# A change to a kernel

A Trainium2 kernel in raw Bass. Each change is traced through the code before it is run; then its result is given, and at the end why.

## The inputs

From the reference program:

~~~python
D_MODEL = 1024
BATCH = 1
SEQ = 512
DEPTH = 1
GRID_W = 64
ATT_HEADS = 8
ATT_KV_HEADS = 2
ATT_HEAD_DIM = 64
ATT_WIDTH = ATT_HEADS * ATT_HEAD_DIM
ATT_KV_WIDTH = ATT_KV_HEADS * ATT_HEAD_DIM
ROPE_AXIS_DIM = ATT_HEAD_DIM // 2
ROPE_THETA = 10000.0
Q_BLOCK = 128
HG_HEADS = 4
HG_F_DIM = 128
HG_I_DIM = 128
HG_F_WIDTH = HG_HEADS * HG_F_DIM
HG_WIDTH = HG_HEADS * HG_I_DIM
HG_CHUNK = 64
MIN_FORGET = 1e-6
N_BRANCHES = 2
N_EXPERTS = 16
EC_CAPACITY_FACTOR = 2
EXPERT_FF = 2048
NORM_EPS = 1e-6
IN_SPLITS = (ATT_WIDTH, ATT_KV_WIDTH, ATT_KV_WIDTH,
             HG_F_WIDTH, HG_F_WIDTH, HG_F_WIDTH,
             HG_WIDTH, HG_WIDTH,
             N_BRANCHES * D_MODEL)
IN_WIDTH = sum(IN_SPLITS)
D_MIX = D_MODEL
C_CONV = D_MIX // 2
C_POOL = D_MIX - C_CONV
CONV_HEADS = 8
CONV_WIDTH = 31
POOL_WINDOWS = (2, 4, 8, 16)
N_POOL_GROUPS = len(POOL_WINDOWS)
POOL_GROUP = C_POOL // N_POOL_GROUPS
D_IN = 2 * C_CONV + C_POOL
RMS_EPS = 1e-6
LN_EPS = 1e-5
def setup_inputs(seed=0):
    out = dict(first_inputs(seed))
    for name, value in second_inputs(seed + 1).items():
        if name != "x":
            out[name + "_2"] = value
    return out
def setup_inputs(seed=0):
    import zlib
    import numpy as np
    out = dict(_drawn_inputs(seed))
    spreads = {}
    factors = {'ada_b': 4.084,
     'norm_mix_w': 8.0,
     'norm_ffn_w': 7.7,
     'q_norm_w': 8.0,
     'k_norm_w': 8.0,
     'hg_norm_w': 8.0,
     'b_in_2': 57.424,
     'b_dw_2': 115.526,
     'ln_b_2': 200.0,
     'g_mix_2': 8.0,
     'ln_g_2': 64.0,
     's_pool_2': 8.0,
     'g_ffn_2': 8.0}
    for name, (base, spread) in spreads.items():
        noise = np.random.default_rng([zlib.crc32(name.encode()), seed]).standard_normal(out[name].shape)
        drawn = base * np.exp(spread * noise) if base else spread * noise
        out[name] = __import__('jax').numpy.asarray(drawn.astype(out[name].dtype))
    for name, factor in factors.items():
        out[name] = (out[name] * factor).astype(out[name].dtype)
    return out
~~~

## The kernel

This version passes the check below. Parts that the changes do not touch are left out, as marked.

~~~python
from contextlib import ExitStack
import numpy as np
import concourse.bass as bass
from concourse import mybir
F32 = mybir.dt.float32
F32R = mybir.dt.float32r
U32 = mybir.dt.uint32
ALU = mybir.AluOpType
ACT = mybir.ActivationFunctionType
AX = mybir.AxisListType.X
S, D, TC = 512, 1024, 4
BASE = 16512
KD = D // 128
NE, CAP, FF = 16, 64, 2048
LEVELS = (1, 2, 4, 8, 16, 32, 64)
NL = len(LEVELS)
WIN = (2, 4, 8, 16)
# ... lines 18 to 26 stand in the diff
VEC = {}
_o = 0
for _n, _w in (("nmw", 8), ("nfw", 8), ("qn", 1), ("kn", 1), ("lb", 8), ("hgw", 1), ("bin", 12), ("wdw", 124),
               ("bdw", 4), ("lng", 4), ("lnb", 4), ("spool", 4), ("gmix", 8), ("gffn", 8), ("c", 8),
               ("wr", 128), ("wpool", 512)):
# ... lines 32 to 38 stand in the diff
AR = 52992
O_CST, O_VEC, O_SMALL = 0, NCST, NCST + NVEC
GATE1, GATE2 = HEAD - 2048, HEAD - 1024
HT = WORK
QQ, KK = HT + 4096, HT + 6144
TTA, TTB = KK + 2048, KK + 4096
Q0 = TTB + 1024
PT = Q0 + 1024
VP = PT + 4096
QT = VP + 1024
KDUP = QT + 2048
VA = KDUP + 1024
PB = VA + 512
PTA = PB + 1536
OATT = PTA + 2048
OHG = OATT + 2048
SGH = OHG + 2048
TMP = SGH + 1024
HGT = TMP + 2048
KC = HGT + 1024
assert KC + 1024 <= AR
X0, XS = QQ, PT
ACC, ADAB = TMP, PTA
MG, ACC2 = QQ, TTA
ACC1 = GATE1
X = QT
XS2, H2T = HT, HT + 4096
AFFT, WKT = X + 4096, X + 4608
# ... lines 67 to 76 stand in the diff
YC = CV + 2048
TP = YC + 2048
DG = TP + 2048
assert DG + 31 * 128 <= X
PSB = X + 4096
YP = PSB + 2048 + 64
PLT = [YP + 2048, YP + 2048 + 544]
XS3, XS4 = U, XNT
HIDO = WORK
TQ = HIDO + FT * 512
XHO = TQ + 2048
assert XHO + 4096 <= X
WO = X + 4096
XLO = WO + 8192
assert XLO + 4096 <= AR
def ring_plan():
    keys = [("ada", k) for k in range(8)]
    for pr in range(2):
        keys += [("hq", pr), ("hf", pr, 0), ("hf", pr, 1), ("hv", pr), ("hg", pr)]
        if pr == 0:
            keys += [("at", n) for n in range(3)]
    slots = [i % 6 for i in range(len(keys))]
    bg = [("bg", h, br) for h in range(2) for br in range(2)]
    ada = lambda i: [(("ada", 8 + 2 * i), 4), (("ada", 9 + 2 * i), 5)]
    more = [(bg[0], 0)] + ada(0) + [(bg[1], 1), (bg[2], 2)] + ada(1) + [(bg[3], 0)] + ada(2)
    rest = [("cb", 0), ("cb", 1), ("c0", 2), ("c1", 2), ("cb", 2), ("c0", 3), ("c1", 3), ("cb", 3)]
    for i, key in enumerate(rest):
        more += [(key, (1, 2, 0)[i % 3])] + (ada(3 + i) if i < 5 else [])
    more += [(("wo", n), (3, 4, 5, 0)[n]) for n in range(4)]
    keys += [key for key, _ in more]
    slots += [slot for _, slot in more]
    ex = []
    for e in range(NE):
# ... lines 110 to 117 stand in the diff
    uses, plan = {}, {}
    before = {}
    for key, s in zip(keys, slots):
        uses[s] = uses.get(s, 0) + (2 if key[0] == "cb" else 1)
        plan[key] = (s, uses[s], before.get(s))
        before[s] = key
    return plan
def weave(*gens, until=None):
    gens = [g if isinstance(g, tuple) else (g, 1) for g in gens]
    while gens:
        for g in list(gens):
            for _ in range(g[1]):
                try:
                    next(g[0])
                except StopIteration:
                    gens.remove(g)
                    if g[0] is until:
                        return
                    break
def seq(*gens):
    for g in gens:
        yield from g
class Own:
    def __init__(self, e, sem):
        self.e, self.sem, self.n = e, sem, 0
    def __call__(self, ins):
        ins.then_inc(self.sem, 1)
        self.n += 1
        self.e.wait_ge(self.sem, self.n)
SEMS = (
    "l_vec l_cst l_x l_ab l_gf l_out "
    "own_act own_dve p_zero a_c d_lb0 a_lb d_ada "
    "r_a r_d sc1 t_pe t_d t_a ac_pe "
    "hp_pe hp_sg hp_sn hp_v hp_q hp_f gt_pe gt_s gt_d "
    "lv_pe lv_dg lv_kc lv_st lv_cp lv_c128 lv_c256 lv_sq lv_ln lv_rs lv_o1 lv_og "
    "ap_pe ap_sq ap_n ap_ln ap_rs ap_w ap_r ap_s ap_c ap_q ap_k ap_v ap_va "
    "at_s at_m at_e at_p at_t at_c at_av at_o bg_pe bg_a "
    "mg_ga mg_gb mg_pa mg_pb mg_sa mg_sb mg_a mg_b mg_m ar_pe ar_a ad_d "
    "wo_pe wo_t wo_x rt_pe rt_e rt_d "
    "x_g x_oh x_xa x_xd x_ow x_ot x_oc x_gu x_sl x_hd x_ht x_hc x_dn x_ym x_cb x_ca "
    "pads dg i2_pe gl_sg gl_u cv_pe cv_a cv_d pw_in pw_o po_pe po_y mu_pe dv sqv vr_pe ln_a y_d y_a "
    "o2_pe o2_x sx_h sx_l fs_h fs_l fs_p ff_pe ff_s ff_m hs_h hs_l dn_pe dn_e fin_x fin_a fin_o"
).split()
def build(nc, t, out):
    with ExitStack() as ctx:
        parts = []
        for name, start, end in (("stay", 0, HEAD), ("ring", HEAD, WORK), ("work", WORK, AR)):
            parts.append((start, end, nc.alloc_sbuf_tensor_at(name, [128, end - start], F32, offset=BASE + 4 * start)))
        PS = ctx.enter_context(nc.psum_tensor("ps", [128, 8, 512], F32))
        s = {n: ctx.enter_context(nc.semaphore(n)) for n in SEMS}
        ring = [ctx.enter_context(nc.semaphore(f"r{i}")) for i in range(len(SLOT))]
        plan = ring_plan()
        got = {key: (ring[slot], 16 * use) for key, (slot, use, _) in plan.items()}
        def area(rows, o, n):
            for start, end, tensor in parts:
                if start <= o < end:
                    assert o + n <= end
                    return tensor[rows, o - start:o - start + n]
        def at(o, n):
            return area(slice(0, 128), o, n)
        def rows(a, b, o, n):
            return area(slice(a, b), o, n)
        def raw(o, dims):
            b = at(o, 1)
            return bass.AP(b.tensor, b.offset, [b.ap[0]] + [list(d) for d in dims])
        def raw_ps(bk, o, dims):
            b = PS[:, bk, o:o + 1]
            return bass.AP(b.tensor, b.offset, [b.ap[0]] + [list(d) for d in dims])
        def bank(b, n=512, o=0):
            return PS[:, b, o:o + n]
        def cst(n):
            return at(O_CST + CST[n][0], CST[n][1])
        def vec(n):
            return at(O_VEC + VEC[n][0], VEC[n][1])
        def vcol(n, i):
            return at(O_VEC + VEC[n][0] + i, 1)
        small_top = [O_SMALL]
# ... lines 195 to 201 stand in the diff
        def flat(key):
            return at(SLOT[plan[key][0]], W)
        def part(name, o, n, dtype=F32R):
            return nc.alloc_sbuf_tensor_at(name, [128, n], dtype, offset=BASE + 4 * o)
        ident, ones, tri, iota = cst("ident"), cst("ones"), cst("tri"), cst("iota")
        one_row = rows(0, 1, O_CST + CST["ones"][0], 128)
        XH, XL = part("xh", XHO, 4096), part("xl", XLO, 4096)
        WH = [part(f"wh{i}", WO + 4096 * i, 2048) for i in range(2)]
        WL = [part(f"wl{i}", WO + 4096 * i + 2048, 2048) for i in range(2)]
        hidf = part("hidf", HIDO, FT * 512, F32)
        csg, cact = small(8), small(8)
        lbe, lbr, lbs, lbv, oml = small(8), small(8), small(8), small(8), small(8)
        st1, st2, st3, st4, fin = small(8), small(8), small(8), small(8), small(8)
        sh1, sc1, sh2, sc2 = small(8), small(8), small(8), small(8)
        ast = small(32)
        lg, aff, rst, m8, mskT, posf = small(64), small(64), small(16), small(8), small(64), small(64)
        xv = t["x"].rearrange("b (c p) d -> p (b c) d", p=128)
        ov = out.rearrange("b (c p) d -> p (b c) d", p=128)
        hTk = lambda k: at(HT + 512 * k, 512)
        hT_lhs = lambda k, tc: at(HT + 512 * k + 128 * tc, 128)
        xn = lambda k: at(XNT + 512 * k, 512)
        r3 = lambda o: at(o, 64).rearrange("p (c e) -> p c e", c=4)
        r16 = lambda o: raw(o, [(1, 4), (0, 16)])
        diag = lambda hh: raw(PT + 2048 * hh, [(640, 4), (1, 128)])
        def rooms(x, kept=SLOT[3]):
            return kept + 512 * x if x < 4 else TMP + 512 * (x - 4)
        def lv_use(pr, u):
            return (2, 3, 6, 7)[u % 4] if pr == 0 else u % 2
        def lv_free(pr, u):
            if u < 2:
                return s["lv_dg"], 2 * pr + u + 1
            if u < 16:
                return s["lv_cp"], 14 * pr + u - 1
            if u < 18:
                return s["lv_c128"], 2 * pr + u - 15
            if u < 22:
                return s["lv_c256"], 4 * pr + u - 17
            return (s["lv_o1"], 2 * pr + (u - 20) // 2) if u % 2 == 0 else (s["lv_ln"], 2 * pr + (u - 21) // 2)
        def col(w, n):
            return w[:, n * 256:(n + 1) * 256].rearrange("(k p) n -> p k n", p=128)
        w_in, w2c = t["w_in"], t["w_in_2"]
        def source(key):
            kind = key[0]
            if kind == "ada":
                j, k = key[1] // 8, key[1] % 8
                return t["ada_w"][k * 128:(k + 1) * 128, j * 2048:(j + 1) * 2048]
            if kind in ("hq", "hv", "hg"):
                return col(w_in, {"hq": 3, "hv": 9, "hg": 11}[kind] + key[1])
            if kind == "hf":
                return col(w_in, 5 + 2 * key[2] + key[1])
            if kind == "at":
                return col(w_in, key[1])
            if kind == "bg":
                return col(w_in, 13 + 4 * key[2] + key[1])
            if kind in ("c0", "c1"):
                return col(w_in, (13 if kind == "c0" else 17) + key[1])
            if kind in ("wo", "o2"):
                return col(t["w_out" if kind == "wo" else "w_out_2"], key[1])
            if kind in ("eg", "eu"):
                return t["w_exp_gate" if kind == "eg" else "w_exp_up"][key[1], key[2] * 128:(key[2] + 1) * 128, :]
            if kind == "ed":
                return t["w_exp_down"][key[1], key[2] * 256:(key[2] + 1) * 256, :].rearrange("(k p) n -> p k n", p=128)
            if kind == "i2":
                return col(w2c, key[1])
            f = key[1]
            if f < 22:
                return col(t["w_up_2" if f % 2 else "w_gate_2"], f // 2)
            n = f - 22
            return t["w_down_2"][n * 256:(n + 1) * 256, :].rearrange("(k p) n -> p k n", p=128)
        def rooms_of(key):
            kind = key[0]
            if kind in ("ada", "eg", "eu"):
                return flat(key)
            if kind == "ed" or (kind == "ff" and key[1] >= 22):
                return piece(key, 2)
            return piece(key, 8)
        I2 = {3: 3, 1: 4, 2: 7, 0: 8, 5: 10, 4: 12}
        def last_reader(key):
            kind = key[0]
            if kind == "ada":
                return s["d_ada"], key[1] + 1
            if kind in ("hq", "hf", "hv"):
                return s["hp_pe"], 8 * key[1] + {"hq": 2, "hv": 8}.get(kind, 4 + 2 * key[-1])
            if kind == "hg":
                return s["gt_pe"], 2 * key[1] + 2
            if kind == "at":
                return (s["ap_pe"], 2 * key[1] + 2) if key[1] < 2 else (s["ap_v"], 1)
            if kind == "bg":
                return s["bg_pe"], 4 * key[1] + 2 * key[2] + 2
            if kind == "c0":
                return s["mg_ga"], 2 * key[1] - 2
            if kind == "c1":
                return s["mg_gb"], 2 * key[1] - 2
            if kind == "cb":
                return s["mg_pb"], 2 * key[1] + 2
            if kind == "wo":
                return s["wo_pe"], 5 + key[1]
            if kind == "eg":
                return s["x_gu"], 16 * key[1] + 2 * key[2] + 1
            if kind == "eu":
                return s["x_gu"], 16 * key[1] + 2 * key[2] + 2
            if kind == "ed":
                return s["x_dn"], 8 * key[1] + key[2] + 1
            if kind == "i2":
                return s["i2_pe"], I2[key[1]]
            if kind == "o2":
                return s["o2_pe"], 5 + key[1]
            return (s["fs_p"], 1) if key[1] == 0 else (s["fs_l"], key[1])
        def turned_k(i, k):
            return s["t_d" if k % 2 == 0 else "t_a"], 4 * i - 4 + k // 2 + 1
        def turns(i, k):
            return s["t_pe"], 8 * i - 8 + k + 1
        def normed(i, c):
            return s["r_d"], 4 * i - 4 + c + 1
        def rooted(i, c):
            return s["r_a"], 4 * i - 4 + c + 1
        block = ctx.enter_context(nc.Block())
        @block.sync
        def _(e):
            for key, (slot, _, before) in plan.items():
                if before is not None:
                    e.wait_ge(*last_reader(before))
# ... lines 324 to 336 stand in the diff
                        e.wait_ge(s["wo_pe"], 8)
                        e.wait_ge(s["rt_pe"], 1)
                if key[0] == "cb":
                    for i, n in enumerate(("w_branch_att", "w_branch_hg")):
                        src = t[n][:, 256 * key[1]:256 * key[1] + 256].rearrange("(k p) n -> p k n", p=128)
                        e.dma_start(piece(key)[:, 4 * i:4 * i + 4, :], src).then_inc(ring[slot], 16)
                else:
                    e.dma_start(rooms_of(key), source(key)).then_inc(ring[slot], 16)
        @block.tensor
        def _(e):
            def dense_T(bk, key, j, rhs, nk=8, off=0, each=None):
                for k in range(nk):
                    if each is not None:
                        each(k)
                    i = e.matmul(bank(bk), piece(key)[:, off + k, 128 * j:128 * j + 128], rhs(k), start=(k == 0), stop=(k == nk - 1))
                return i
            def dense_tok(bk, key, tc, n, lhs, o=0, c0=0):
                for k in range(8):
                    i = e.matmul(bank(bk, n, o), lhs(k, tc), piece(key)[:, k, c0:c0 + n], start=(k == 0), stop=(k == 7))
                return i
            def ada_cols(acc, half, bk, o, bias):
                for i in range(8):
                    n = half * 1024 + 128 * i
                    p = e.matmul(bank(bk, 1, o + i), at(acc + n, 128), ones[:, 0:1], start=True, stop=not bias)
                    if bias:
                        p = e.matmul(bank(bk, 1, o + i), rows(0, 1, ADAB + n, 128), rows(0, 1, O_CST + CST["ones"][0], 1),
                                     start=False, stop=True)
                return p
            def turn(xs, banks, ready, free, done, behind=None):
                for k in range(KD):
                    bk = banks[k % 4]
                    for c in range(TC):
                        if k == 0:
                            e.wait_ge(*ready(c))
                        if c == 0:
                            free(k)
                        i = e.transpose(bank(bk, 128, 128 * c), at(xs + 1024 * c + 128 * k, 128), ident)
                    i.then_inc(done, 1)
                    if behind is not None:
                        behind(k)
            e.wait_ge(s["d_ada"], 8)
            e.wait_ge(s["l_cst"], 16)
            ada_cols(ACC, 0, 7, 0, False)
            ada_cols(ACC, 1, 7, 8, False).then_inc(s["ac_pe"], 1)
            def t1_free(k):
                if k >= 4:
                    e.wait_ge(*turned_k(1, k - 4))
            turn(XS, [0, 1, 2, 3], lambda c: normed(1, c), t1_free, s["t_pe"])
            def hT_ready(k):
                e.wait_ge(*turned_k(1, k))
            def hg_proj(pr):
                for g in range(8):
                    bk = g % 2
                    if g < 2 and pr == 1:
                        e.wait_ge(*((s["ap_w"], 5), (s["ap_va"], 1))[g])
                    elif g in (2, 3):
                        e.wait_ge(s["hp_q"], 2 * pr + g - 1)
                    elif g >= 4:
                        e.wait_ge(s["hp_sn"], 4 * pr + g - 3)
                    if g < 6:
                        key = ("hq", pr) if g < 2 else ("hf", pr, g // 2 - 1)
                        if g % 2 == 0:
                            e.wait_ge(*got[key])
                        if g < 2 and pr == 0:
                            e.wait_ge(*turned_k(1, 4 + g))
                        dense_T(bk, key, g % 2, hTk, each=hT_ready if (pr, g) == (0, 0) else None).then_inc(s["hp_pe"], 1)
                    else:
                        key, h = ("hv", pr), g - 6
                        if h == 0:
                            e.wait_ge(*got[key])
                        for tc in (2 * h, 2 * h + 1):
                            p = dense_tok(bk, key, tc, 256, hT_lhs, 256 * (tc % 2))
                        p.then_inc(s["hp_pe"], 1)
                    yield
            def hg_gate(pr, banks):
                key = ("hg", pr)
                for j in range(2):
                    if j == 0:
                        e.wait_ge(*got[key])
                    if pr == 0:
                        e.wait_ge(s["hp_v"], j + 1)
                    elif j == 0:
# ... lines 419 to 423 left out
            def head_norm(i):
# ... lines 425 to 429 left out
                e.matmul(bank(4), cst("bo64"), at(TMP + 1024 * (i % 2), 512), start=True, stop=True).then_inc(s["ap_n"], 1)
# ... lines 431 to 433 left out
                e.matmul(bank(5), cst("rot"), at(TMP + 1024 * (i % 2) + 512, 512), start=True, stop=True).then_inc(s["ap_r"], 1)
# ... lines 435 to 454 left out
            def lv_bank(pr, u):
# ... lines 456 to 458 left out
                elif pr == 0:
                    if u < 2:
                        e.wait_ge(*turned_k(1, 6 + u))
                    elif u == 3:
# ... lines 463 to 514 left out
            def hg_out(pr):
                for hh in range(2):
# ... lines 517 to 529 left out
                    e.matmul(bank(bk2), cst("o128"), at(HGT, 512), start=True, stop=True).then_inc(s["lv_pe"], 1)
# ... lines 531 to 544 left out
            def attention():
# ... lines 546 to 560 left out
                def turn_p(n):
# ... lines 562 to 566 left out
                    for jc in range(TC):
                        p = e.transpose(bank(6, 128, 128 * jc), at(PB + 512 * (n % 3) + 128 * jc, 128), ident)
# ... lines 569 to 599 left out
            def ada_row(acc, n, bk):
                e.matmul(bank(bk), ones, at(acc + n, 512), start=True, stop=False)
                e.matmul(bank(bk), one_row, rows(0, 1, ADAB + n, 512), start=False, stop=True).then_inc(s["ar_pe"], 1)
            for d in range(8):
                half, j = d // 2, d % 2
                b0 = 4 * (d % 2)
                if d >= 4:
# ... lines 607 to 612 left out
                    elif d == 5:
# ... lines 614 to 636 left out
                elif d == 1:
# ... lines 638 to 645 left out
                elif d >= 2:
# ... lines 647 to 653 left out
            def second_gate(u):
# ... lines 655 to 661 left out
                elif u == 2:
# ... lines 663 to 677 left out
            def wo_free(u):
                if u == 0:
                    e.wait_ge(s["mg_sa"], 3)
                elif u == 1:
                    e.wait_ge(s["mg_sb"], 3)
                elif u == 2:
                    e.wait_ge(s["mg_a"], 7)
                elif u == 3:
                    e.wait_ge(s["mg_b"], 7)
                elif u == 4:
                    e.wait_ge(s["mg_sa"], 4)
                elif u == 5:
# ... lines 690 to 706 left out
            def by_token():
                for tc in range(TC):
                    p = e.transpose(bank(5, 16, 16 * tc), rows(0, 16, WKT + 128 * tc, 128), rows(0, 16, O_CST, 16))
# ... lines 710 to 714 left out
            for tc in range(TC):
                p = e.transpose(PS[0:16, 4, 128 * tc:128 * tc + 128], at(aff + 16 * tc, 16), ident)
# ... lines 717 to 720 left out
            for back in range(TC):
                p = e.matmul(bank(4, 64 - 16 * back, 16 * back), tri if back == 0 else ones, at(mskT, 64 - 16 * back), start=(back == 0), stop=(back == 3))
            p.then_inc(s["rt_pe"], 1)
            def gather(p):
                e.wait_ge(s["x_oh"], p + 1)
                for k in range(KD):
# ... lines 727 to 732 left out
                    for c in range(TC):
                        i = e.matmul(bank(5 + k // 4, 128, 128 * (k % 4)), at(XS2 + 1024 * c + 128 * k, 128), at(OH + 128 * c, 128),
# ... lines 735 to 737 left out
            def weights_back(p):
                e.wait_ge(s["x_ow"], p + 1)
                e.wait_ge(s["x_hc"], 8 * p + 4)
                for c in range(TC):
                    i = e.transpose(bank(7, 128, 128 * c), at(OHW + 128 * c, 128), ident)
                i.then_inc(s["x_ot"], 1)
            def combine(p):
                e.wait_ge(s["x_oc"], p + 1)
                e.wait_ge(s["x_ym"], 4 * p + 4)
                for tc in range(TC):
                    for dh in range(2):
# ... lines 749 to 752 left out
                        e.matmul(bank(6 + dh), at(OHWT + 128 * tc, 128), at(YE + 512 * dh, 512), start=True, stop=True).then_inc(s["x_cb"], 1)
            gather(0)
            for ex in range(NE):
                z, p = ex % 2, ex // 2
                for k in range(KD):
                    if z == 0:
                        e.wait_ge(s["x_xa" if k < 4 else "x_xd"], 4 * p + k % 4 + 1)
                    for fb in range(4):
                        if k == 0:
                            if ex == 0:
                                e.wait_ge(*turned_k(2, 4 + fb))
                            else:
                                e.wait_ge(s["x_hd"], 4 * ex - 3 + fb)
                        for gu, kind in ((0, "eg"), (1, "eu")):
                            key = (kind, ex, k)
# ... lines 768 to 779 left out
                for fb in range(4):
                    e.wait_ge(s["x_hd"], 4 * ex + fb + 1)
                    if fb >= 2:
                        e.wait_ge(s["x_hc"], 4 * ex + fb - 1)
                    elif z == 0 and p > 0:
                        e.wait_ge(s["x_ca"], 8 * p - 1 + fb)
                    elif fb == 1 and z == 1:
                        e.wait_ge(s["x_oc"], p + 1)
                    elif fb == 0 and (z == 0 or p + 1 < NE // 2):
                        e.wait_ge(s["x_xd"], 4 * (p + z) + 4)
                    elif fb == 0:
                        e.wait_ge(s["x_hc"], 4 * ex - 1)
                    for q in range(4):
                        i = e.transpose(bank(6 + fb % 2, 64, 64 * q), rows(64, 128, SG + 512 * fb + 128 * q, 128), rows(64, 128, O_CST + 64, 64))
                    i.then_inc(s["x_ht"], 1)
                for n in range(8):
                    key = ("ed", ex, n)
                    e.wait_ge(*got[key])
                    if n == 0:
                        e.wait_ge(s["x_hc"], 4 * ex + 4)
                        if ex > 0:
                            e.wait_ge(s["x_ym"], 2 * ex)
                    for k in range(2):
                        for dh in range(2):
                            i = e.matmul(PS[64 * dh:64 * dh + 64, 4, :], at(HIDT + 64 * (2 * n + k), 64),
# ... lines 805 to 848 left out
            for i in (3, 2, 0, 1):
# ... lines 850 to 853 left out
                p = e.matmul(bank(4), cst("o512"), at(CV + 512 * i, 512), start=(i == 3), stop=(i == 1))
# ... lines 855 to 859 left out
            for i in range(4):
                e.wait_ge(s["sqv"], i + 1)
                p = e.matmul(bank(5), cst("o512"), at(TP + 512 * i, 512), start=(i == 0), stop=(i == 3))
# ... lines 863 to 867 left out
            def o2_free(u):
                if u < 4:
                    e.wait_ge(*((s["po_y"], 2), (s["pw_in"], 4), (s["po_y"], 3), (s["po_y"], 4))[u])
                elif u == 4:
                    e.wait_ge(s["cv_a"], 1)
                elif u == 5:
# ... lines 874 to 886 left out
            def dense_3(bk, i, j, each=None):
                for k in range(KD):
                    if each is not None:
# ... lines 890 to 907 left out
            for n in range(FT // 2):
# ... lines 909 to 912 left out
                for k in range(2):
                    f = 2 * n + k
                    for tc in range(TC):
                        o = slice(512 * k + 128 * tc, 512 * k + 128 * tc + 128)
                        for q, (l, w) in enumerate(((HH, WH), (HH, WL), (HL, WH))):
                            for dh in range(2):
                                if f == 0 and q == 0:
# ... lines 920 to 922 left out
                                    elif b == 6:
                                        e.wait_ge(s["o2_x"], 5)
                                    elif b == 7:
                                        e.wait_ge(s["o2_x"], 6)
                                    elif b == 5:
# ... lines 928 to 937 left out
        def _(e):
# ... lines 939 to 942 left out
            e.dma_start(at(O_CST, NCST), t["cst"]).then_inc(s["l_cst"], 16)
# ... lines 944 to 948 left out
            def rms(x, scr, st, chunks, ready, done):
                for c in chunks:
                    ready(c)
                    own(e.activation(at(scr + 1024 * (c % 2), 1024), at(x + 1024 * c, 1024), ACT.Square, scale=1.0 / 32, accum_out=at(st + c, 1)))
                    e.activation(at(st + 4 + c, 1), at(st + c, 1), ACT.Sqrt, bias=cst("eps6")).then_inc(done, 1)
# ... lines 954 to 966 left out
            def hg_proj(pr):
                for g in range(8):
# ... lines 969 to 974 left out
                    elif g < 6:
# ... lines 976 to 995 left out
            def head_norm(i):
# ... lines 997 to 1001 left out
                e.activation(at(o, 512), bank(4), ACT.Ln, bias=cst("eps6")).then_inc(s["ap_ln"], 1)
# ... lines 1003 to 1052 left out
            def hg_out(pr):
                for hh in range(2):
# ... lines 1055 to 1062 left out
                    e.activation(at(HGT + 512, 512), bank(lv_use(pr, u + 1)), ACT.Ln, bias=cst("eps6")).then_inc(s["lv_ln"], 1)
# ... lines 1064 to 1066 left out
            def branch_gates():
                for x in range(8):
# ... lines 1069 to 1074 left out
                    elif x >= 4:
# ... lines 1076 to 1119 left out
            e.dma_start(at(X, 4096).rearrange("p (c d) -> p c d", c=4), xv).then_inc(s["l_x"], 16)
# ... lines 1121 to 1125 left out
            for d in range(4, 8):
# ... lines 1127 to 1130 left out
                elif d >= 6:
# ... lines 1132 to 1135 left out
                if d == 6:
                    ada_row(0, GATE1)
# ... lines 1138 to 1144 left out
            rms(X, SCR2, st2, range(4), r2_ready, s["r_a"])
# ... lines 1146 to 1155 left out
            for ex in range(NE):
                z, p = ex % 2, ex // 2
                e.wait_ge(s["x_gu"], 16 * ex + 16)
                for fb in range(4):
                    e.activation(rows(64, 128, SG + 512 * fb, 512), PS[0:64, fb, :], ACT.Silu).then_inc(s["x_sl"], 1)
                if z == 1:
# ... lines 1162 to 1164 left out
                    e.activation(at(OHWT, 512), bank(7), ACT.Copy).then_inc(s["x_oc"], 1)
                for fb in range(4):
                    e.wait_ge(s["x_ht"], 4 * ex + fb + 1)
                    e.activation(at(HIDT + 256 * fb, 256), bank(6 + fb % 2, 256), ACT.Copy).then_inc(s["x_hc"], 1)
            e.wait_ge(s["x_ca"], 64)
            gf = bass.AP(t["g_final_2"].tensor, t["g_final_2"].offset, [[0, 128], [1, 1024]])
            e.dma_start(at(GATE1, 1024), gf).then_inc(s["l_gf"], 16)
            rms(X, TP, st3, range(4), lambda c: None, s["r_a"])
# ... lines 1173 to 1198 left out
            e.activation(at(U, 512), bank(5), ACT.Ln, bias=cst("eps5")).then_inc(s["ln_a"], 1)
# ... lines 1200 to 1212 left out
            rms(X, DG, st4, range(4), r4_ready, s["r_a"])
# ... lines 1214 to 1255 left out
            for tc in range(TC):
                e.wait_ge(s["fin_x"], 2 * tc + 2)
                own(e.activation(at(HIDO + 1024 * tc, 1024), at(X + 1024 * tc, 1024), ACT.Square, scale=1.0 / 32, accum_out=at(fin + tc, 1)))
                e.activation(at(fin + 4 + tc, 1), at(fin + tc, 1), ACT.Sqrt, bias=cst("eps6")).then_inc(s["fin_a"], 1)
# ... lines 1260 to 1263 left out
        def _(e):
# ... lines 1265 to 1304 left out
            def hg_proj(pr):
                for g in range(8):
# ... lines 1307 to 1311 left out
                    elif g < 6:
# ... lines 1313 to 1333 left out
            def head_norm(i):
# ... lines 1335 to 1340 left out
                e.tensor_tensor(at(o, 512), bank(5), cst("ropes"), ALU.mult).then_inc(s["ap_s"], 1)
# ... lines 1342 to 1351 left out
            def hg_levels(pr):
                yield
                tcur, tnext, tn = TTA, TTB, 1024
                for li, h in enumerate(LEVELS + (128,)):
# ... lines 1356 to 1372 left out
                    if h < 128:
# ... lines 1374 to 1377 left out
                        for hh in range(2):
# ... lines 1379 to 1382 left out
                            mask = raw(O_CST + CST["lev"][0] + 128 * li, [(0, 4), (1, 128)]).bitcast(U32)
# ... lines 1384 to 1463 left out
            for h in range(2):
                for n in range(4):
# ... lines 1466 to 1470 left out
                    elif u >= 2:
                        e.wait_ge(s["wo_x"], u - 1)
                    ta = at(YE + 512 * (n % 2), 512).rearrange("p (a n) -> p a n", a=2)
                    pv = bank(u % 6).rearrange("p (a n) -> p a n", a=2)
                    xa = raw(X + 2048 * h + 256 * n, [(1024, 2), (1, 256)])
                    e.tensor_tensor(ta, pv, raw(GATE1 + 256 * n, [(0, 2), (1, 256)]), ALU.mult).then_inc(s["wo_t"], 1)
# ... lines 1477 to 1486 left out
                rms(2, X, XS2, st2, (2 * h, 2 * h + 1), r2_ready)
# ... lines 1488 to 1516 left out
            def one_hot(p):
# ... lines 1518 to 1520 left out
                e.tensor_tensor(hot(OH), raw(O_CST + CST["iota"][0], [(0, 4), (0, 2), (1, 64)]),
                                raw(posf + 2 * p, [(16, 4), (1, 2), (0, 64)]), ALU.is_equal).then_inc(s["x_oh"], 1)
            def weighted(p):
# ... lines 1524 to 1526 left out
                e.tensor_tensor(hot(OHW), hot(OH), raw(aff + 2 * p, [(16, 4), (1, 2), (0, 64)]), ALU.mult).then_inc(s["x_ow"], 1)
# ... lines 1528 to 1532 left out
            def add_back(p, n):
                tc, dh = n // 2, n % 2
                xa = at(X + 1024 * tc + 512 * dh, 512)
# ... lines 1536 to 1541 left out
            for ex in range(NE):
                z, p = ex % 2, ex // 2
                for fb in range(4):
                    e.wait_ge(s["x_sl"], 4 * ex + fb + 1)
                    sg = rows(64, 128, SG + 512 * fb, 512)
# ... lines 1547 to 1554 left out
                e.wait_ge(s["x_dn"], 8 * ex + 8)
                if ex == 0:
                    e.wait_ge(s["ar_a"], 4)
                for dh in range(2):
                    e.tensor_tensor(rows(64 * z, 64 * z + 64, YE + 512 * dh, 512), PS[64 * dh:64 * dh + 64, 4, :],
# ... lines 1560 to 1567 left out
            rms(3, X, XS3, st3, range(4), lambda c: None)
# ... lines 1569 to 1597 left out
            def pool_window(g):
# ... lines 1599 to 1606 left out
                own(e.tensor_tensor(at(cur, 16), at(cur, 16), at(O_CST + CST["popc"][0] + 16 * g, 16), ALU.mult))
# ... lines 1608 to 1630 left out
            for h in range(2):
                for n in range(4):
                    u = 4 * h + n
                    e.wait_ge(s["o2_pe"], u + 1)
                    xa = raw(X + 2048 * h + 256 * n, [(1024, 2), (1, 256)])
                    e.tensor_tensor(xa, xa, bank((0, 1, 2, 3, 6, 7)[u % 6]).rearrange("p (a n) -> p a n", a=2), ALU.add).then_inc(s["o2_x"], 1)
                rms(4, X, XS4, st4, (2 * h, 2 * h + 1), lambda c: e.wait_ge(s["o2_x"], 4 * (c // 2) + 4))
# ... lines 1638 to 1672 left out
            for tc in range(TC):
                for dh in range(2):
                    e.wait_ge(s["dn_e"], 2 * tc + dh + 1)
                    xa = at(X + 1024 * tc + 512 * dh, 512)
# ... lines 1677 to 1682 left out
                e.scalar_tensor_tensor(out=at(HIDO + 1024 * tc, 1024), in0=at(X + 1024 * tc, 1024), scalar=at(fin + 4 + tc, 1),
                                       in1=at(GATE1, 1024), op0=ALU.mult, op1=ALU.mult).then_inc(s["fin_o"], 1)
        @block.gpsimd
        def _(e):
            e.memset(at(ACC, 2048), 0.0).then_inc(s["p_zero"], 1)
            e.wait_ge(s["l_cst"], 16)
            for i in range(5):
# ... lines 1690 to 1692 left out
                e.tensor_tensor(at(o2, 512), at(o2, 512), cst("ropec"), ALU.mult).then_inc(s["ap_c"], 1)
            e.wait_ge(s["x_ca"], 64)
            for k in range(31):
                e.tensor_scalar(at(DG + 128 * k, 128), ident, at(O_VEC + VEC["wdw"][0] + 93 + k, 1), None, ALU.mult).then_inc(s["dg"], 1)
            e.wait_ge(s["fs_h"], 1)
            e.tensor_tensor(WL[0][:, :], flat(("ff", 0)), WH[0][:, :].bitcast(F32), ALU.subtract).then_inc(s["fs_p"], 1)
def constants():
    p = np.arange(128)
    c = np.zeros((128, NCST), np.float32)
    def put(n, v):
        c[:, CST[n][0]:CST[n][0] + CST[n][1]] = v
    put("ident", np.eye(128))
    put("ones", 1.0)
    put("tri", p[:, None] < p[None, :])
    put("bo64", (p[:, None] // 64 == p[None, :] // 64) / 64.0)
    rot = np.zeros((128, 128))
    for m in range(128):
        if m % 32 < 16:
            rot[m + 16, m] = -1.0
        else:
            rot[m - 16, m] = 1.0
    put("rot", rot)
    put("o128", 1.0 / 128)
    put("o512", 1.0 / 512)
    put("iota", np.arange(64)[None, :])
    tt = np.arange(16)
    put("popc", np.concatenate([w / np.minimum(tt + 1, w) for w in WIN])[None, :])
# ... lines 1720 to 1725 left out
    put("ropec", np.cos(ang))
    put("ropes", np.sin(ang))
    put("eps6", 1e-6)
    put("eps5", 1e-5)
    x = p[:, None] ^ p[None, :]
    put("lev", np.concatenate([x >= h for h in LEVELS], 1))
# ... lines 1732 to 1764 left out
~~~

## The check

Each version is built for the chip and then run in the instruction-level simulator with its race detector on. The run must end, and the outputs must be finite and agree with the reference within bounds. A version can fail by a data race, a semaphore race, a deadlock, NaN or inf, wrong values, a read of memory that it has not written, or a refusal by the build. The simulator fills memory that was never written with NaN and refuses most reads of bytes that still belong to an earlier tile.

## Change 1, to the kernel above

~~~diff
--- before.py
+++ after.py
@@ -18,9 +18,8 @@
 FT = 22
 CST = {}
 _o = 0
-for _n, _w in (("ident", 128), ("ones", 128), ("tri", 128), ("bo64", 128), ("rot", 128), ("o128", 128),
-               ("o512", 128), ("iota", 64), ("popc", 64), ("ropec", 512), ("ropes", 512), ("eps6", 1), ("eps5", 1),
-               ("lev", 128 * 7)):
+for _n, _w in (("ident", 128), ("ones", 128), ("tri", 128), ("o512", 128), ("iota", 64), ("popc", 64), ("eps6", 1), ("eps5", 1),
+               ("bo64", 128), ("o128", 128), ("rot", 128), ("ropec", 512), ("ropes", 512), ("lev", 128 * 7)):
     CST[_n] = (_o, _w)
     _o += _w
 NCST = _o
@@ -32,7 +31,7 @@
     VEC[_n] = (_o, _w)
     _o += _w
 NVEC = _o
-NSMALL = 900
+NSMALL = 960
 W, NR0 = 2048, 6
 HEAD = -(-(NCST + NVEC + NSMALL) // 8) * 8 + 2048
 WORK = HEAD + NR0 * W
@@ -67,10 +66,11 @@
 SG = XS2 + 4096
 YE = X - 1024
 XET, HIDT = X + 4096, X + 5120
-OH, OHW, OHWT = X + 6144, X + 6656, X + 7168
-SLOT = [HEAD + W * i for i in range(NR0)] + [SG + W * (i + 1) for i in range(5)] + [OHWT + 512 + W * i for i in range(4)]
+OH, OHW, OHWT = GATE1, GATE1 + 512, O_SMALL + NSMALL - 512
+DEAD = O_CST + CST["rot"][0]
+SLOT = [HEAD + W * i for i in range(NR0)] + [SG + W * (i + 1) for i in range(5)] + [HIDT + 1024 + W * i for i in range(5)] + [DEAD]
 SCR2 = X + 4096
-assert SLOT[10] + W <= YE and SLOT[14] + W <= AR
+assert SLOT[10] + W <= YE and SLOT[15] + W <= AR and DEAD + W <= NCST
 XNT = XS2
 U = XNT + 4096
 CV = U + 4 * 542
@@ -110,8 +110,8 @@
         for k in range(KD):
             ex += [("eg", e, k), ("eu", e, k)]
         ex += [("ed", e, n) for n in range(8)]
-    cycle = (8, 11, 12, 13, 14, 10, 9, 1, 2, 7, 3, 4, 5, 0, 6)
-    slots += [cycle[i % 15] for i in range(len(ex))]
+    cycle = (8, 16, 12, 13, 14, 15, 10, 9, 1, 2, 7, 11, 3, 4, 5, 0, 6)
+    slots += [cycle[i % 17] for i in range(len(ex))]
     tail = [("i2", c) for c in (3, 1, 2, 0, 5, 4)] + [("o2", n) for n in range(4)] + [("ff", f) for f in range(33)]
     slots += [i % 6 for i in range(len(tail))]
     keys += ex + tail
@@ -195,7 +195,7 @@
         def small(n):
             o = small_top[0]
             small_top[0] += n
-            assert small_top[0] <= O_SMALL + NSMALL
+            assert small_top[0] <= OHWT
             return o
         def piece(key, k=8):
             return at(SLOT[plan[key][0]], W).rearrange("p (k n) -> p k n", k=k)
@@ -324,13 +324,13 @@
                 if key == ("wo", 0):
                     e.wait_ge(s["mg_m"], 4)
                 if key[0] in ("eg", "eu") and before is None:
-                    if slot == 8:
+                    if slot in (8, 16):
                         e.wait_ge(s["mg_m"], 1)
-                    elif slot >= 11:
+                    elif slot >= 12:
                         e.wait_ge(s["mg_pb"], 8)
-                    elif slot >= 9:
+                    elif slot in (9, 10):
                         e.wait_ge(s["mg_m"], 8)
-                    elif slot == 7:
+                    elif slot in (7, 11):
                         e.wait_ge(s["ac_pe"], 3)
                         e.wait_ge(s["ar_pe"], 4)
                     elif slot == 6:
~~~

### Trace

**Step 1, the diff.**
- Hunk 1 reorders CST so that rot, ropec, ropes and lev come last.
- Hunk 2 sets NSMALL from 900 to 960, which moves HEAD and all that follows.
- Hunk 3 puts OH and OHW on GATE1 and OHWT at the end of the small area. Five slots (11 to 15) start at HIDT + 1024, and slot 16 lies at DEAD, over rot and the constants after it.
- Hunk 4 makes the expert cycle 17 long, with slot 6 last.
- Hunk 5 bounds `small` by OHWT.
- Hunk 6 regroups the first-use waits: slots 8 and 16, 12 and up, 9 and 10, 7 and 11, then 6.

**Step 2, constants.** New offsets are ident 0, ones 128, tri 256, o512 384, iota 512, popc 576, eps6 640, eps5 641, bo64 642, o128 770, rot 898, ropec 1026, ropes 1538, lev 2050 to 2946. NCST remains 2946. DEAD = 898 and 898 + 2048 = 2946, so `DEAD + W <= NCST` holds exactly. `rows(0, 16, O_CST, 16)` and `O_CST + 64` need ident at offset 0, and it is there.

**Step 3, space.** NVEC sums to 843. 2946 + 843 + 960 = 4749, rounded to 4752, so HEAD = 6800 and WORK = 19088. Then X = 36496, YE = 35472, SG = 23184, HIDT = 41616, TMP = 48784, and KC + 1024 = 52880 against AR 52992. Slot 10 ends at 35472 = YE. Slots 11 to 15 start at 42640, 44688, 46736, 48784 and 50832, and the last ends at 52880. In bytes the work area grows by 224 and AR is unchanged; the asserts hold.

**Step 4, small area and OHWT.** OHWT = 3789 + 448 = 4237, ending at 4749, below GATE1 at 4752. The printed `small` calls sum to 16 + 40 + 40 + 32 + 32 + 280 = 440, and the limit is 448. Any call on a left-out line is not visible. The semaphore names number 134, plus 17 ring semaphores gives 151, under the 256 on the core, of which some are reserved.

**Step 5, OH and OHW over GATE1.** Could the one-hot matrix overwrite a gate still needed? The last reader is the vector queue's `raw(GATE1 + 256 * n, ...)` with `wo_t`, and the printed `one_hot` code comes later on that queue. Each product feeds an addition into X, from which routing and posf are made. At the far end, `e.wait_ge(s["x_ca"], 64)` stands before the g_final load into GATE1, and that count follows every gather and `weights_back`. GATE2 is not touched. No fault appears in the printed lines.

**Step 6, slot 16 over constants.** Its first load is expert key index 1, ("eu", 0, 0), with `if slot in (8, 16): e.wait_ge(s["mg_m"], 1)`. Is a rope or level constant still being read? The first merge needs a projection over all OATT and OHG rows, hence every attention head (rot, ropes, ropec) and every level. Second-half code shows only o512, popc, iota, ident, ones, tri, eps6 and eps5. The dependency runs through left-out lines, but the printed ones show no later reader.

**Step 7, slot 11.** It covers X + 6144 to X + 8192: the upper half of ADAB (PTA ends at X + 7168) and the first half of OATT. Its own waits are `ac_pe` 3 and `ar_pe` 4, where the old slot at X + 7680 waited for `mg_pb` 8. Does OATT lose protection? The cycle puts slot 11 at index 11. The sync queue has passed slot 12 at index 2 (`mg_pb` 8) and slot 10 at index 6 (`mg_m` 8) before it issues that DMA. The blocking waits order it. SCR2 ends at X + 6144, where slot 11 begins.

**Step 8, slots 12 to 15.** All four are first loaded at indices 2 to 5, with eg or eu keys, after `mg_pb` 8. The previous slots reached from X + 7680 to X + 15872 under the same wait; the new ones add only the last 512 of KC, a buffer of the earlier scan stage.

**Step 9, slot 6.** For one expert, keys are 8 pairs eg/eu, indices 0 to 15, then ed from index 16. The old cycle had slot 6 at index 14, key ("eg", 0, 7). The new cycle has index 12 slot 3, 13 slot 4, 14 slot 5, 15 slot 0, 16 slot 6. So slot 6 is first used by ("ed", 0, 0). The guard reads `if key[0] in ("eg", "eu") and before is None`. `before` is None, but the kind is "ed", so the branch is not entered. Its `elif slot == 6` body, `e.wait_ge(s["wo_pe"], 8)` and `e.wait_ge(s["rt_pe"], 1)`, is never executed.

**Step 10, does something else supply these waits?** Slot 0's previous key is ("wo", 3), so index 15 waits `wo_pe` 5 + 3 = 8. That replaces the first one. Slots 3, 4 and 5 wait for `wo_pe` 5, 6 and 7; slots 1 and 2 wait for `mg_gb` 4 and `mg_pb` 8; slots 7 and 11 for `ac_pe` and `ar_pe`. None concerns `rt_pe` or the second transposition.

**Step 11, the bytes.** Slot 6 is SG + 2048 = 25232 to 27280. H2T = HT + 4096 = 23184, and eight 512-wide transposed chunks fill 23184 to 27280, so chunks 4 to 7 are slot 6. They are written after the last output projection: residual add, `rms(2, ...)`, the transposes and the `turned_k(2, k)` copies, then read by the router matmuls that raise `rt_pe`. After `wo_pe` 8 the sync queue issues the ("ed", 0, 0) load at once. That write is unordered with the copies into H2T and the router's reads. The writing lines are left out, but the H2T definition and the skipped `rt_pe` wait fit.

**Step 12, later trips.** From index 17 every slot has a previous key, and `last_reader` supplies the wait; slot 6's second load waits for `x_dn` 1. Only the first load is exposed. Its landing early would spoil ed (0, 0), landing late would spoil routing.

**Step 13, weighing.** The missing wait leaves a DMA write over H2T with no path of order on any schedule, so the race detector should report it before any wrong value is compared. Space and the other overlays appear sound. The forecast is a data race on slot 6.

Verdict before the run: it fails with a data race (chance of passing: 4 in 100).

### Result

The version failed with a data race.

~~~text
RaceCondition: Single-core race (core 0)
WRITE(work_51) without proper synchronization with prior op WRITE(work_51) that updates r6 to 16, but this WRITE only waited on r6 >= 0. The prior op is SDMA packets on HWDGE queue of SP (qSPDynamicHW) engines 0,1,2,3,4,5,6,7,8,9,10,11,12,13,14,15 (#73 on engine 0).
Prior Instruction I-201 :  SP DMACopy out=[dt.float32@work_51_set+6144:[[33904, 128], [1024, 2], [1, 1024]]] in=[dt.float32@in_w_exp_down_set:[[1024, 128], [131072, 2], [1, 1024]]] queue=qSPDynamicHW mode=Copy oob_is_err=True cce_op=AluOpType.bypass single_packet=False ant_dge_precooked=True  update:S[r6]+=16
Current Instruction I-9632 : DVE TensorScalarPtr wait:S[t_pe]>=13 out=[dt.float32@work_51_set+6144:[[33904, 128], [1, 512]]] in=[dt.float32@ps_set:[[4096, 128], [1, 512]], dt.float32@stay_49_set+3913:[[6800, 128], [1, 1]], dt.float32@stay_49_set+3905:[[6800, 128], [1, 1]]] op0=AluOpType.mult reverse0=False op1=AluOpType.add reverse1=False apply_transpose=False is_tensor_scalar_addr=False is_scalar_tensor_tensor=False is_tensor_tensor_scan=False negate_second_output=False  update:S[t_d]++1
~~~

## Trying a fix

Steps 9 to 11 found this. I-201 is the ("ed", 0, 0) load into slot 6, raising r6 to 16; I-9632 is the DVE copy of a transposed chunk into H2T. The guard must also admit "ed", so that the existing slot 6 waits run.

~~~diff
--- before.py
+++ after.py
@@ -324,5 +324,5 @@
                 if key == ("wo", 0):
                     e.wait_ge(s["mg_m"], 4)
-                if key[0] in ("eg", "eu") and before is None:
+                if key[0] in ("eg", "eu", "ed") and before is None:
                     if slot in (8, 16):
                         e.wait_ge(s["mg_m"], 1)
~~~

Slot 6 is the only one of the 17 whose first key is an "ed", so the patch adds just its waits for `wo_pe` 8 and `rt_pe` 1. Routing needs no load queued behind that point, and all of expert 0's gate and up loads are already issued, so no deadlock should follow. The remaining risk is a second race, hidden so far, in the other overlays: OH and OHW over GATE1, or slots 11 to 16. Their printed waits look sufficient. Chance of passing: 88 in 100.

The patched version passed the check.

The run confirms the forecast: no deadlock, and no second race showed in the simulator; the patched version was not run on a chip. The patch cures the fault and keeps the whole change. The loads queued behind slot 6's first fill are held back no further: the next one, ("ed", 0, 1) into slot 8, already waits for `x_gu` 1, which the tensor queue reaches only after the router step. Moving slot 6 to an earlier entry of the expert cycle would be another place to mend.

## Why change 1 failed

A first load into bytes that an earlier phase still uses must be ordered after that phase's last use, by a wait of its own or by an earlier wait on the same queue, since no previous key of the slot supplies one. The overlay of slot 6 on `H2T` sets this rule. Before the change, an `eg` key filled the slot first and so met the guard.

A chip would likely be harmed (not run). The Trainium skill's architecture overview calls unsynced concurrent access a real hazard: an early load is overwritten by the transposed chunks, a late one destroys router input.

The trace in hindsight. The forecast before the first run was right. Step 9 decided it by counting keys against the new cycle, and step 11 placed the clash. One side remark is false: step 3 says that the work area grows by 224 bytes, but WORK moves up from 19032 to 19088 with AR unchanged, so the area from WORK to AR shrinks by 224 bytes; the addresses and asserts of that step hold. The message settles step 11's doubt about the left-out writer: the vector queue writes chunk 4 there, unordered with the load. The patched version's pass supports, for the simulator only, the overlays of steps 5, 6, 7 and 8. Steps 5, 6 and 11 rested partly on left-out lines. Step 4 left unseen `small` calls open; the build of the patched version passed the assert that bounds them.

To carry over. When a slot cycle is lengthened or reordered, recompute which key first fills each slot, and check that a first-use guard filtering by key kind still admits that key.
